# Transformer trunk with delta-rule recurrence, indexed attention and feed-forward layers

A Trainium2 kernel in Tile, and a series of changes to it. Each change is traced through the code, then its result is given.

`trunk` streams weight units from HBM by `nc.sync` DMAs into `wraw` tiles, splits them into `whi` and `wlo`, and forms most products with them in `mm3` from three matmuls into one PSUM tile. Tokens are handled as two ranges, A with 272 columns and B with 256, and the recurrence works on chunks of 32 columns with the heads in two 64-partition halves. Generators for `proj`, `prep`, `lmat`, `inverse`, `scan`, `bonus` and `post` are interleaved, most of them as chains, and the flags in `R.have` hold a chain back until what it needs has been issued. PSUM tiles come from the tags `acc` with four slots, `bg` with three and `ry` with one. Instructions on different engines are ordered by the tracked accesses to the tiles they share.

## The inputs

The reference program's inputs, by name, type and shape:

~~~text
x: float32 [1, 512, 1024]
meta: float32 [16, 1024]
norm_g: float32 [2, 3, 1024]
ffn_w_in: float32 [2, 2, 1024, 5632]
ffn_w_out: float32 [2, 2, 2816, 1024]
rk_mix: float32 [1, 6, 1024]
rk_w_r: float32 [1, 1024, 1024]
rk_w_k: float32 [1, 1024, 1024]
rk_w_v: float32 [1, 1024, 1024]
rk_w_o: float32 [1, 1024, 1024]
rk_w0: float32 [1, 1024]
rk_w1: float32 [1, 1024, 64]
rk_w2: float32 [1, 64, 1024]
rk_a0: float32 [1, 1024]
rk_a1: float32 [1, 1024, 64]
rk_a2: float32 [1, 64, 1024]
rk_g1: float32 [1, 1024, 160]
rk_g2: float32 [1, 160, 1024]
rk_k_k: float32 [1, 1024]
rk_k_a: float32 [1, 1024]
rk_r_k: float32 [1, 16, 64]
rk_lnx_g: float32 [1, 1024]
rk_lnx_b: float32 [1, 1024]
at_w_in: float32 [1, 1024, 2120]
at_q_g: float32 [1, 64]
at_k_g: float32 [1, 64]
at_w_o: float32 [1, 1024, 1024]
~~~

## The kernel

This version passes the check below. Parts that the changes do not touch are left out, as marked.

~~~python
import math
from contextlib import ExitStack, contextmanager
import numpy as np
import concourse.bass as bass
import concourse.tile as tile
from concourse import mybir
from concourse._compat import with_exitstack
F32 = mybir.dt.float32
F32R = mybir.dt.float32r
I32 = mybir.dt.int32
AF = mybir.ActivationFunctionType
OP = mybir.AluOpType
AX = mybir.AxisListType
D = 1024
DT = 8
T = 528
NMETA = 16
FF = 2816
FT = 22
NTOK = 512
A = (0, 272)
B = (272, 528)
QA = (16, 272)
QB = (272, 528)
EPS = 1e-6
BIG = 1e30
TOPK = 128
CH = 32
GROUPS = ((0, 6), (6, 12), (12, 18), (18, 22))
IDX_W = 584
KVQ_W = 512
NG, MIX, W0, A0, KK, KA, RK, LNG, LNB = 0, 48, 96, 104, 112, 120, 128, 136, 144
QG, OKA = 152, 154
NVEC = 162
EHALF = math.exp(-0.5)
UP = 17.0
FULL = {"pA": 2000.0, "pB": 1500.0, "f01a": 1500.0, "kvqA": 1500.0, "f10b": 1500.0, "f11a": 3000.0}
EVENTS_FIRST, EVENTS_EVERY = 9, 8
def blk(key, k, m):
    return (key, k, m * 128, (m + 1) * 128)
def first_tiles(f0, f1):
    return [(f, m) for f in range(f0, f0 + 3) for m in range(2)] + [(f, 2) for f in range(f0, f0 + 3)] + \
        [(f, m) for f in range(f0 + 3, f1) for m in range(3)]
# ... lines 44 to 58 left out
PHASE = [[[d] for d in range(6)] + [[6, 7]], [[0, 1]] + [[d] for d in range(2, 6)] + [[6, 7]]]
# ... lines 60 to 88 left out
def out_blocks():
    g2 = [[blk("g2", k, m) for k in range(2)] for m in range(DT)]
    s = [b for m in range(3) for b in g2[m]]
    for d in range(DT):
        s += g2[d + 3] if d + 3 < DT else []
        s += [blk("wo", d, m) for m in range(3)]
    return s + [blk("wo", d, m) for m in range(3, DT) for d in range(DT)]
def idx_blocks():
    return [("idx", d, g * 292, (g + 1) * 292) for g in range(2) for d in range(DT)]
def kvq_blocks():
    return [("kvq", d, g * KVQ_W, (g + 1) * KVQ_W) for g in range(3) for d in range(DT)]
def ao_blocks():
    return [blk("ao", d, m) for m in range(DT) for d in range(DT)]
STAGES = (("ffn", 0, 0), ("proj",), ("ffn", 0, 0), ("out",), ("proj",), ("ffn", 0, 1), ("out",), ("ffn", 1, 0),
# ... lines 103 to 117 left out
def unit_width(u):
    (_, _, c0, c1), at = u[-1]
    return at + c1 - c0
# ... lines 121 to 129 left out
class Weights:
    def __init__(self, nc, pool, wall, units, raw_bufs, bufs, ahead):
        self.nc, self.pool, self.wall, self.units = nc, pool, wall, units
        self.raw_bufs, self.bufs, self.ahead = raw_bufs, bufs, ahead
        self.flat = [(u, p) for u, unit in enumerate(units) for p in unit]
        self.start = 128 * np.concatenate([[0], np.cumsum([unit_width(u) for u in units])])
        self.pos = self.nraw = self.nhi = self.nlo = 0
        self.raw, self.hi, self.lo = {}, {}, {}
    def load(self):
        u = self.nraw
        self.nraw += 1
        n = unit_width(self.units[u])
        r = self.pool.tile([128, 1024], F32, name="wraw", bufs=self.raw_bufs)
        c0 = int(self.start[u])
        self.nc.sync.dma_start(r[:, :n], self.wall[c0:c0 + 128 * n].rearrange("(p n) -> p n", n=n))
        self.raw[u] = r[:, :n]
    def round(self, last):
        n = len(self.units)
        while self.nhi <= min(last, n - 1):
# ... lines 149 to 151 left out
            hi = self.pool.tile([128, 1024], F32R, name="whi", bufs=self.bufs)
# ... lines 153 to 155 left out
    def split(self, last):
        while self.nlo <= min(last, len(self.units) - 1):
# ... lines 158 to 160 left out
            lo = self.pool.tile([128, 1024], F32R, name="wlo", bufs=self.bufs)
# ... lines 162 to 164 left out
    def prefetch(self, n):
        if self.pos < len(self.flat):
            self.split(self.flat[self.pos][0] + n)
    def take(self, piece):
        u, (p, at) = self.flat[self.pos]
        assert p == piece, (self.pos, p, piece)
        self.split(u + self.ahead)
        if at >= 512:
            self.round(u + self.ahead + 1)
        self.pos += 1
        s = slice(at, at + piece[3] - piece[2])
        return self.hi[u][:, s], self.lo[u][:, s]
class Clock:
    PRICE = {"tensor": (2, 0.417), "vector": (75, 1.042), "scalar": (90, 0.834), "gpsimd": (90, 2.3)}
    SIGNAL, OWN = 250.0, 130.0
    DMA, DMA_ISSUE, DMA_BYTE = 2000.0, 60.0, 0.0031
    def __init__(self):
        self.t = dict.fromkeys((*self.PRICE, "sync", "dma"), 0.0)
        self.chain = self.table = None
        self.slot, self.seen, self.free, self.count, self.bufs = {}, {}, {}, {}, {}
    def tile(self, ap, bufs):
        x = ap.tensor
        k = self.count[x.tag] = self.count.get(x.tag, -1) + 1
        self.slot[x.name] = (x.tag, k % bufs)
        self.bufs[x.tag] = bufs
    def span(self, ap):
        row = ap.ap[0][0] or 1
        lo = ap.offset % row
        p = ap.offset // row
        return p, p + ap.ap[0][1], lo, lo + sum((n - 1) * s for s, n in ap.ap[1:]) + 1
    def when(self, engine, ap, write):
        name = ap.tensor.name
        slot = self.slot.get(name, name)
# ... lines 198 to 254 left out
    def __init__(self, engine, name, clock):
        self.engine, self.name, self.clock = engine, name, clock
    def __getattr__(self, key):
        f = getattr(self.engine, key)
        def call(*args, **kw):
            r = f(*args, **kw)
            self.clock.add(self.name, key, args, kw)
            return r
        return call
class Core:
    def __init__(self, nc, clock):
        for k in (*Clock.PRICE, "sync"):
            setattr(self, k, Timed(getattr(nc, k), k, clock))
class Pool:
    def __init__(self, pool, bufs, clock):
        self.pool, self.bufs, self.clock = pool, bufs, clock
    def tile(self, *args, **kw):
        t = self.pool.tile(*args, **kw)
        self.clock.tile(t, kw.get("bufs", self.bufs))
        return t
class Chain:
    def __init__(self, gen):
        self.gen, self.ready = gen, 0.0
class Lag:
    def __init__(self):
        self.queue = []
    def later(self, ticks, f):
        self.queue.append([ticks, f])
    def tick(self):
        now, keep = [], []
        for e in self.queue:
            e[0] -= 1
            (now if e[0] <= 0 else keep).append(e)
        self.queue = keep
        for _, f in now:
            f()
    def flush(self):
        while self.queue:
            self.tick()
class Split:
    def __init__(self, pool, n, r, name, bufs=1):
        self.t0 = r[0]
        self.hi = pool.tile([128, n, r[1] - r[0]], F32R, name=name + "_hi", bufs=bufs)
        self.lo = pool.tile([128, n, r[1] - r[0]], F32R, name=name + "_lo", bufs=bufs)
    def at(self, k, r):
        s = slice(r[0] - self.t0, r[1] - self.t0)
        return self.hi[:, k, s], self.lo[:, k, s]
CST = (("ident", 128), ("bd", 128), ("mask", 64), ("reset", 297), ("hsel", 2), ("causal", 128), ("cos", 80),
       ("sin", 80), ("expand", 1024))
CST_EXPAND = sum(w for k, w in CST if k != "expand")
def constants():
    c = {"ident": np.eye(128), "bd": np.kron(np.eye(2), np.ones((64, 64)))}
    s, t = np.arange(CH)[:, None], np.arange(CH)[None, :]
    c["mask"] = np.tile(np.concatenate([s < t, s <= t], 1), (4, 1))
    c["reset"] = np.tile((np.arange(297) % 33 != 0)[None, :], (128, 1))
# ... lines 310 to 316 left out
    ang = np.tile(pos[:, :, None].astype(np.float32) * inv.astype(np.float32), 2)
# ... lines 318 to 321 left out
def trunk(ctx, tc, wall, units, h0, vec, cstd, gqk, out, stop=None, gap=0.0, share=400.0, slack=200.0, fulls={}):
# ... lines 323 to 325 left out
    def tile_pool(name, bufs=1, **kw):
        with tc.tile_pool(name=name, bufs=bufs, **kw) as pool:
            yield Pool(pool, bufs, clock)
    consts = ctx.enter_context(tile_pool("consts"))
    wpool = ctx.enter_context(tile_pool("wpool"))
    work = ctx.enter_context(tile_pool("work", 2))
    psum = ctx.enter_context(tile_pool("psum", space=bass.MemoryType.PSUM))
    dram = ctx.enter_context(tile_pool("dram", space=bass.MemoryType.DRAM))
    ctx.enter_context(tc.manual_schedule())
    W = Weights(nc, wpool, wall, units, raw_bufs=4, bufs=4, ahead=2)
    h = consts.tile([128, DT, T], F32, name="h")
    def load_h(r, d0, d1):
        nc.sync.dma_start(h[:, d0:d1, r[0]:r[1]], h0[:, d0:d1, r[0]:r[1]])
# ... lines 339 to 345 left out
    vecs = consts.tile([128, NVEC], F32, name="vecs")
    nc.gpsimd.dma_start(vecs[:, :154], vec)
    cst = {}
    def load_constants(pool, *keys):
        c0 = 0
        for k, w in CST:
            if k in keys:
                cst[k] = pool.tile([128, w], F32, name=k)
                nc.gpsimd.dma_start(cst[k], cstd[:, c0:c0 + w])
            c0 += w
# ... lines 356 to 359 left out
    ones = consts.tile([128, 128], F32, name="ones")
    nc.vector.memset(ones, 1.0 / D)
    small = consts.tile([128, 4], F32, name="small")
# ... lines 363 to 365 left out
    def col(c):
        return vecs[:, c:c + 1]
    def bank():
        return psum.tile([128, 512], F32, name="acc", bufs=4)
    def bbank(tag="bg"):
        return psum.tile([128, 512], F32, name=tag, bufs={"bg": 3, "ry": 1}[tag])
    def mm3(p, w, x, first, last):
        nc.tensor.matmul(p, w[0], x[0], start=first, stop=False)
        nc.tensor.matmul(p, w[0], x[1], start=False, stop=False)
        nc.tensor.matmul(p, w[1], x[0], start=False, stop=last)
    def split(hi, lo, src):
        nc.scalar.activation(hi, src, AF.Copy)
        nc.vector.tensor_sub(lo, src, hi.bitcast(F32))
    def newton(y, x, it, a):
        nc.vector.tensor_scalar(it, x.bitcast(I32), 1, None, op0=OP.logical_shift_right)
        nc.vector.tensor_scalar(y.bitcast(I32), it, -1.0, 1597463007.0, op0=OP.mult, op1=OP.add)
        for _ in range(3):
            nc.vector.tensor_mul(a, x, y)
            nc.vector.scalar_tensor_tensor(a, a, -0.5, y, op0=OP.mult, op1=OP.mult)
            nc.vector.scalar_tensor_tensor(y, a, 1.5, y, op0=OP.add, op1=OP.mult)
    class Norm:
        def __init__(self, i):
            self.gcol = NG + 8 * i
            self.ss, self.last, self.rstd = {}, {}, {}
        def add(self, d, r, lag=None):
            n = r[1] - r[0]
            hs = h[:, d, r[0]:r[1]]
            def square():
                if d == 0 or d == DT - 1:
                    t = work.tile([128, 272], F32, name="last" if d else "ss", bufs=2)
                    (self.last if d else self.ss)[r] = t
                else:
                    t = work.tile([128, 272], F32, name="tb", bufs=4)
# ... lines 399 to 403 left out
        def stat(self, r, keep=True):
# ... lines 405 to 414 left out
            st = work.tile([128, 3, 4], F32, name="nst", bufs=1)
            it = work.tile([128, 4], I32, name="nsti", bufs=1)
# ... lines 417 to 420 left out
            def spread():
# ... lines 422 to 426 left out
                if keep:
                    self.rstd[r] = work.tile([128, 272], F32, name="rstd", bufs=2)
# ... lines 429 to 432 left out
            spread()
        def apply(self, d, r, dst):
            n = r[1] - r[0]
            nc.vector.scalar_tensor_tensor(dst, h[:, d, r[0]:r[1]], col(self.gcol + d), self.rstd[r][:, :n],
                                           op0=OP.mult, op1=OP.mult)
        def steps(self, X, r):
            n = r[1] - r[0]
            ts = {}
            for d in range(DT + 1):
                if d < DT:
                    ts[d] = work.tile([128, 288], F32, name="tb", bufs=4)
# ... lines 444 to 449 left out
        def gain(self, d, X, r):
            hi, lo = X.at(d, r)
            hs, g = h[:, d, r[0]:r[1]], col(self.gcol + d)
            nc.scalar.activation(hi, hs, AF.Copy, scale=g)
            nc.vector.scalar_tensor_tensor(lo, hs, g, hi.bitcast(F32), op0=OP.mult, op1=OP.subtract)
        def to(self, X, r):
            self.stat(r, keep=False)
            for _ in self.steps(X, r):
                pass
    def residual(m, r, p, c):
        s = slice(*r)
        nc.vector.scalar_tensor_tensor(h[:, m, s], p, c, h[:, m, s], op0=OP.mult, op1=OP.add)
    def ffn(l, j, r, X, HID, nxt=None, done=None, groups=(0, 4), norm=None):
# ... lines 463 to 465 left out
        def gate_up(pg, pu, f):
            g = work.tile([128, 288], F32, name="ta")
            t = work.tile([128, 288], F32, name="tb", bufs=4)
# ... lines 469 to 480 left out
        def finish(m, p, last):
            residual(m, r, p[:, :n], 0.5)
            if last and nxt:
                nxt.add(m, r, lag)
            if last and done:
                done(m, r)
# ... lines 487 to 549 left out
    def beside(*gens):
        chains.extend(Chain(g) for g in gens)
        return chains[-len(gens)]
    def step(c):
        clock.chain = c
        x = next(c.gen, "end")
# ... lines 556 to 581 left out
    def drain():
        stuck = []
        while chains:
            c = min((c for c in chains if c not in stuck), key=lambda c: c.ready)
            clock.t["tensor"] = max(clock.t["tensor"], c.ready)
            stuck = [] if step(c) else stuck + [c]
    def early(main, norm, r, at=12, X=None, start=0):
        steps = spread = None
        own = Chain(None)
        def mine(f, *a):
            clock.chain = own
            x = f(*a)
            clock.chain = None
            return x
# ... lines 596 to 610 left out
    class Range:
        def __init__(self, r):
# ... lines 613 to 616 left out
            self.have = set()
            self.parts = [(0, 8, 32), (8, 9, 16)] if self.pad else [(0, 8, 32)]
            self.L, self.T = {}, {}
    hnlast = consts.tile([128, DT, 1], F32, name="hnlast")
    def chunks(ap):
        return ap.rearrange("p (c t) -> p c t", t=CH)
    def proj(R, norm, sp, core, XB):
        r, n, pad, nch = R.r, R.n, R.pad, R.nch
        n0 = n - pad
        hn2 = [core.tile([128, 4, 1 + 288], F32, name="ynat", bufs=2) for _ in range(2)]
        hn = [hn2[d // 4][:, d % 4] for d in range(DT)]
        for i in range(2):
            if pad:
                nc.gpsimd.memset(hn2[i][:, :, 0:1], 0.0)
                nc.gpsimd.memset(hn2[i][:, :, 1 + n0:1 + n], 0.0)
            else:
                nc.vector.tensor_copy(hn2[i][:, :, 0:1], hnlast[:, 4 * i:4 * i + 4])
        if r not in norm.rstd:
            spread = norm.stat(r)
            W.prefetch(1)
            spread()
        xx = [core.tile([128, 4, 288], F32, name="bu", bufs=2) for _ in range(2)]
        if pad:
            for i in range(2):
                nc.gpsimd.memset(xx[i][:, :, n0:n], 0.0)
        xm, late = {}, []
        def mix(i, d):
            x = work.tile([128, 288], F32, name="tb", bufs=4)
            nc.vector.scalar_tensor_tensor(x[:, :n], xx[d // 4][:, d % 4, :n], col(MIX + 8 * i + d),
                                           hn[d][:, 1:1 + n], op0=OP.mult, op1=OP.add)
            hi = sp.tile([128, 288], F32R, name="xm_hi", bufs=XB)
            lo = sp.tile([128, 288], F32R, name="xm_lo", bufs=XB)
            def make():
                nc.scalar.activation(hi[:, :n], x[:, :n], AF.Copy)
                nc.gpsimd.tensor_tensor(lo[:, :n], x[:, :n], hi[:, :n].bitcast(F32), op=OP.subtract)
                xm[i, d] = (hi[:, :n], lo[:, :n])
            if late:
                late.pop()()
            late.append(make)
        queue = [(i, d) for i in (2, 1, 4, 3, 0, 5) for d in range(DT)]
        free = [XB]
        def mixes(k):
            while k and queue and free[0]:
                i, d = queue.pop(0)
                if i == 2:
                    norm.apply(d, r, hn[d][:, 1:1 + n0])
                    nc.vector.tensor_sub(xx[d // 4][:, d % 4, :n0], hn[d][:, 0:n0], hn[d][:, 1:1 + n0])
                mix(i, d)
                if i == 2 and pad:
                    nc.vector.tensor_copy(hnlast[:, d], hn[d][:, n0:n0 + 1])
                free[0] -= 1
                k -= 1
        def need(i, d):
            while (i, d) not in xm:
                if free[0] and queue:
                    mixes(1)
                else:
                    late.pop()()
            return xm[i, d]
        R.AR = core.tile([128, DT, 9, 2, CH], F32, name="AR")
        R.BKV = core.tile([128, DT, 9, 3, CH], F32, name="BKV")
        pa_ = core.tile([128, 2, DT, 297], F32, name="gm")
        R.P = pa_[:, 0].rearrange("p m (c t) -> p m c t", t=33)
        R.a = pa_[:, 1]
        R.sg = core.tile([128, 2, 288], F32, name="sg")
        nc.gpsimd.memset(R.P[:, :, :, 0:1], 0.0)
        lhi = sp.tile([128, 288], F32R, name="lhi")
        llo = sp.tile([128, 288], F32R, name="llo")
        mixes(3)
        def evac(key, m, p):
            dst = R.AR[:, m, :nch, 1] if key == "wr" else R.BKV[:, m, :nch, 1 if key == "wk" else 2]
            nc.scalar.activation(dst, chunks(p), AF.Copy)
            R.have.add((key, m))
        def lora_end(p):
            lf = work.tile([128, 288], F32, name="ta")
            nc.scalar.activation(lf[0:64, :n], p[0:64, :n], AF.Tanh)
            nc.scalar.activation(lf[64:128, :n], p[64:128, :n], AF.Copy)
            split(lhi[:, :n], llo[:, :n], lf[:, :n])
        def decay(m):
            w = W.take(blk("wa2", 0, m))
            pw, pa = bbank(), bbank()
            for i, (v, x) in enumerate(((w[0], lhi), (w[0], llo), (w[1], lhi))):
                for p, s in ((pw, slice(0, 64)), (pa, slice(64, 128))):
                    nc.tensor.matmul(p[:, :n], v[s], x[s, :n], start=i == 0, stop=i == 2)
            y = R.P[:, m].rearrange("p c t -> p (c t)")[:, :33 * nch]
            nc.scalar.activation(R.P[:, m, :nch, 1:33], chunks(pw[:, :n]), AF.Sigmoid, bias=col(W0 + m))
            nc.scalar.activation(R.a[:, m, :n], pa[:, :n], AF.Sigmoid, bias=col(A0 + m))
            nc.vector.tensor_tensor_scan(y, cst["reset"][:, :33 * nch], y, 0.0, op0=OP.mult, op1=OP.add)
        def powers(kind, i):
            ms = slice(4 * i, 4 * i + 4)
            if kind == "E":
                for m in range(4 * i, 4 * i + 4):
                    nc.scalar.activation(R.BKV[:, m, :nch, 0], R.P[:, m, :nch, 1:33], AF.Exp, bias=up, scale=EHALF)
            else:
                nc.scalar.activation(R.P[:, ms, :nch], R.P[:, ms, :nch], AF.Sigmoid, bias=down, scale=-EHALF)
                R.have |= {("P", m) for m in range(4 * i, 4 * i + 4)}
        mixof = {"wk": 2, "lw": 1, "la": 4, "wv": 3, "wr": 0}
        ps, pl, pg = {}, None, None
        for kind, *st in proj_steps():
            if kind == "d":
# ... lines 717 to 720 left out
                mixes(len(ds))
                for m, p in enumerate(ps, 4 * g):
                    for d in ds:
                        w = W.take(blk(key, d, m))
                        yield p[:, :n], *w, *x[d - ds[0]]
                        mm3(p[:, :n], w, x[d - ds[0]], d == 0, d == DT - 1)
                    if ds[-1] == DT - 1:
                        evac(key, m, p[:, :n])
                free[0] += g * len(ds)
                mixes(g * len(ds))
                yield
            elif kind == "lora":
                key, d = st
                if pl is None:
                    pl = bbank("ry")
                mm3(pl[:, :n], W.take(blk(key, d, 0)), need(mixof[key], d), st == ["lw", 0], st == ["la", DT - 1])
                free[0] += 1
                mixes(1)
                if st == ["la", DT - 1]:
                    lora_end(pl)
                yield
            elif kind == "wa2":
                decay(st[0])
                yield
            elif kind in "EP":
                powers(kind, st[0])
            else:
                d = st[0]
                pg = pg or (bank(), bank())
                x = need(5, d)
                for m in range(2):
                    mm3(pg[m][:, :n], W.take(blk("g1", d, m)), x, d == 0, d == DT - 1)
                free[0] += 1
                mixes(1)
                if d == DT - 1:
                    for i, k in ((0, 128), (1, 64)):
                        sg = R.sg[:k, i, :n]
                        nc.scalar.activation(sg, pg[i][:k, :n], AF.Sigmoid)
                yield
        R.have.add("all")
    def prep(R, core):
        n, nch = R.n, R.nch
        q = 96 if R.pad else 128
        nq = n // q
        expand = core.tile([128, 1024], F32, name="prod")
        nc.sync.dma_start(expand[:16], cstd[:16, CST_EXPAND:])
        def pieces(m, p):
            k3 = R.BKV[:, m, :nch, 1]
            b3 = R.BKV[:, m, :nch, 0]
            a = R.a[:, m, :n]
            kk = work.tile([128, 288], F32, name="pa", bufs=1)[:, :n]
            t = work.tile([128, 288], F32, name="pb", bufs=1)[:, :n]
            kc, tk = chunks(kk), chunks(t)
            P = R.P[:, m, :nch, 1:33]
            nc.scalar.activation(t, a, AF.Identity, bias=col(OKA + m), scale=col(KA + m))
            nc.vector.scalar_tensor_tensor(kc, k3, col(KK + m), chunks(p[:, :n]), op0=OP.mult, op1=OP.mult)
            nc.vector.scalar_tensor_tensor(R.AR[:, m, :nch, 0], kc, -1.0, R.P[:, m, :nch, 0:32],
                                           op0=OP.mult, op1=OP.mult)
            nc.gpsimd.tensor_tensor(kk, kk, a, op=OP.mult)
            z = work.tile([128, 288], F32, name="pz", bufs=1)[:, :n]
# ... lines 781 to 783 left out
            nc.vector.scalar_tensor_tensor(b3, chunks(z), 2.0, b3, op0=OP.subtract, op1=OP.mult)
            nc.scalar.activation(R.PC[:, :8, m, 0], R.P[:, m, :8, 32], AF.Copy, scale=math.exp(UP))
            if R.pad:
                nc.scalar.activation(R.PC[:, 8:9, m, 0], R.P[:, m, 8:9, 32 - R.pad], AF.Copy, scale=math.exp(UP))
            nc.vector.scalar_tensor_tensor(k3, tk, -1.0, b3, op0=OP.mult, op1=OP.mult)
            nc.vector.scalar_tensor_tensor(b3, kc, -1.0, b3, op0=OP.mult, op1=OP.mult)
            yield -500
        def squares(m):
            t = work.tile([128, 288], F32, name="pa" if m % 2 else "pb", bufs=1)[:, :n]
            nc.scalar.activation(chunks(t), R.BKV[:, m, :nch, 1], AF.Square, scale=col(KK + m))
            return t
        pss = bbank()
        pv = pss[:, :nq * 16].rearrange("p (q h) -> p q h", h=16)
        t = squares(0)
        for m in range(DT):
            nxt = squares(m + 1) if m < DT - 1 else None
            yield 0 if m else 3000
            for i in range(nq):
                nc.tensor.matmul(pv[:q, i, 2 * m:2 * m + 2], t[:, i * q:(i + 1) * q], cst["hsel"],
                                 start=True, stop=True)
            t = nxt
        ss = work.tile([128, 3, 16], F32, name="kss", bufs=1)[:q, :nq]
        rn = work.tile([128, 3, 16], F32, name="krn", bufs=1)[:q, :nq]
        nc.vector.tensor_scalar(ss, pv[:q], 1e-24, None, op0=OP.max)
        it = work.tile([128, 3, 16], I32, name="kri", bufs=1)[:q, :nq]
        a2 = work.tile([128, 3, 16], F32, name="kra", bufs=1)[:q, :nq]
        newton(rn, ss, it, a2)
        yield 0
        prt = bbank()
        for i in range(nq):
            nc.tensor.transpose(prt[:16, i * q:(i + 1) * q], rn[:, i], ident[:q, :q])
        rt = core.tile([128, 288], F32, name="rs")[:16]
        nc.scalar.activation(rt[:, :n], prt[:16, :n], AF.Copy)
        yield 0
        for m in range(DT + 1):
            if m < DT:
                while ("P", m) not in R.have:
                    yield None
                ahead = bbank()
                nc.tensor.matmul(ahead[:, :n], expand[:16, m * 128:(m + 1) * 128], rt[:, :n], start=True, stop=True)
            if m:
                yield from pieces(m - 1, p)
            p = ahead
        for m in range(DT):
            while ("wr", m) not in R.have:
                yield None
            r3 = R.AR[:, m, :nch, 1]
            nc.vector.tensor_mul(r3, r3, R.P[:, m, :nch, 1:33])
            if m % 2:
                yield -500
    def lmat(R, core):
        R.G = core.tile([128, 9, DT, 64], F32, name="gm")
        for c in range(R.nch):
            yield "bg", R.BKV[:, :, c], R.AR[:, :, c]
            p = bbank()
            pv = p.rearrange("p (m t) -> p m t", t=64)
            for m in range(DT):
                for s in (slice(0, 64), slice(64, 128)):
                    nc.tensor.matmul(pv[s, m], R.BKV[s, m, c, 0:2], R.AR[s, m, c], start=True, stop=True)
            nc.vector.tensor_mul(R.G[:, c], pv, mask[:, None, :].to_broadcast([128, DT, 64]))
            i, (c0, c1, _) = next(x for x in enumerate(R.parts) if c < x[1][1])
            if c == c0:
                R.L[i], R.T[i] = (dram.tile([2, c1 - c0, 8, CH, CH], F32, name=f"{n}{c1 - c0}") for n in "LT")
                done = c0
            if c == c1 - 1 or c % 2 == 0:
                for par in range(2):
                    nc.gpsimd.dma_start(R.L[i][par, done - c0:c + 1 - c0].rearrange("c q s t -> s (c q) t"),
                                      R.G[64 * par:64 * par + 32, done:c + 1, :, 0:32]
                                      .rearrange("s c q t -> s (c q) t"))
                done = c + 1
            if c == c1 - 1:
                R.have.add(("L", i))
    def inverse(R, core):
        def load(i):
            c0, c1, nt = R.parts[i]
            k = 16 * (c1 - c0)
            if nt == CH:
                L = core.tile([128, CH, CH], F32, name="ynat", bufs=2)
            else:
                L = work.tile([128, 288], F32, name="pz", bufs=1)[:, :nt * nt].rearrange("p (s t) -> p s t", t=nt)
            nc.gpsimd.dma_start(L[:k], R.L[i].rearrange("p c q s t -> (p c q) s t")[:, :nt, :nt])
            return L
        def there(i):
            yield 5000
            R.have.add(("T", i))
        nxt = None
        for i, (c0, c1, nt) in enumerate(R.parts):
            while ("L", i) not in R.have:
                yield None
            L = nxt or load(i)
            k = 16 * (c1 - c0)
            pr = core.tile([128, 1024], F32, name="prod")
            if nt == CH:
                TT = core.tile([128, CH, CH], F32, name="ynat", bufs=2)
            else:
                TT = pr[:, 512:512 + nt * nt].rearrange("p (s t) -> p s t", t=nt)
# ... lines 880 to 883 left out
            for t in range(nt - 1):
                a, b = t + 1, nt - 1 - t
                pv = pr[:k, :a * b].rearrange("p (a b) -> p a b", b=b)
                dst = TT[:k, 0:t + 1, t + 1:nt]
                nc.vector.tensor_tensor(pv, TT[:k, 0:t + 1, t:t + 1].to_broadcast([k, a, b]),
                                        L[:k, t:t + 1, t + 1:nt].to_broadcast([k, a, b]), op=OP.mult)
                nc.vector.tensor_add(dst, dst, pv)
                ns += 150 + 2.1 * a * b
# ... lines 892 to 895 left out
            nc.gpsimd.dma_start(R.T[i].rearrange("p c q s t -> (p c q) s t")[:, :nt, :nt], TT[:k])
            for n0, n1 in ((c0, c0 + 1), (c0 + 1, c1)):
                for par in range(2):
                    if n0 < n1:
                        nc.gpsimd.dma_start(R.G[64 * par:64 * par + nt, n0:n1, :, 0:nt]
                                          .rearrange("s c q t -> s (c q) t"),
                                          R.T[i][par, n0 - c0:n1 - c0, :, :nt, :nt].rearrange("c q s t -> s (c q) t"))
            beside(there(i))
        R.have.add("inverse")
    def scan(R, core, S):
        def tiles():
            bu = core.tile([128, 2, DT, 64], F32, name="bu", bufs=2)
            return bu[:, 0], bu[:, 1]
        def transposes(c, half, bkn, uv):
            ms = slice(4 * half, 4 * half + 4)
            yield "bg", R.BKV[:, ms, c]
            p = bbank()
            pv = p.rearrange("p (m j) -> p m j", j=128)
            for m in range(4):
                nc.tensor.transpose(pv[0:96, m], R.BKV[:, 4 * half + m, c], ident)
            nc.scalar.activation(bkn[0:64, ms], pv[0:64, :, 0:64], AF.Copy)
            nc.scalar.activation(bkn[64:128, ms], pv[0:64, :, 64:128], AF.Copy)
            nc.scalar.activation(uv[32:64, ms], pv[64:96, :, 0:64], AF.Copy)
            nc.scalar.activation(uv[96:128, ms], pv[64:96, :, 64:128], AF.Copy)
        nxt = tiles()
        for half in range(2):
            yield from transposes(0, half, *nxt)
        ynat = None
        for c in range(R.nch):
            bkn, uv = nxt
            more = c + 1 < R.nch
            while ("T", next(i for i, x in enumerate(R.parts) if c < x[1])) not in R.have:
                yield None
            yield "ry", S, R.G[:, c], uv
            ry = bbank("ry")
            rv = ry.rearrange("p (m i) -> p m i", i=64)
            for m in range(DT):
                for o in (0, 64):
                    nc.tensor.matmul(rv[o:o + 64, m], R.AR[o:o + 64, m, c], S[o:o + 64, m],
                                     start=m == 0, stop=False, skip_group_check=True)
            for m in range(DT):
                for o in (0, 64):
                    nc.tensor.matmul(rv[o:o + 32, m], R.G[o + 32:o + 64, c, m, 0:32], uv[o + 32:o + 64, m],
                                     start=False, stop=True, skip_group_check=True)
            rs = core.tile([128, DT, 64], F32, name="rs")
            nc.scalar.activation(rs[0:32], rv[0:32], AF.Copy)
            nc.vector.tensor_copy(rs[64:96], rv[64:96])
            if more:
                nxt = tiles()
                yield from transposes(c + 1, 0, *nxt)
            if c % 4 == 3 or not more:
                while "inverse" not in R.have:
                    yield None
                beside(bonus(R, c - c % 4, c % 4 + 1))
            yield "bg", rs
            u = bbank()
            u3 = u.rearrange("p (m i) -> p m i", i=64)
            for m in range(DT):
                for o in (0, 64):
                    nc.tensor.matmul(u3[o:o + 32, m], R.G[o:o + 32, c, m, 0:32], rs[o:o + 32, m],
                                     start=True, stop=True)
            nc.scalar.activation(uv[0:32], u3[0:32], AF.Copy)
            nc.vector.tensor_copy(uv[64:96], u3[64:96])
            if more:
                yield from transposes(c + 1, 1, *nxt)
            yield ry, uv
            def state():
                sp_ = bbank()
                s3 = sp_.rearrange("p (m i) -> p m i", i=64)
                for m in range(DT):
                    for o in (0, 64):
                        nc.tensor.matmul(s3[o:o + 64, m], bkn[o:o + 64, m], uv[o:o + 64, m], start=True, stop=True)
                nc.vector.tensor_add(S, S, s3)
                nc.vector.tensor_mul(S, S, R.PC[:, c].to_broadcast([128, DT, 64]))
            if more:
                yield "bg", bkn, uv
                state()
            for m in range(DT):
                for o in (0, 64):
                    nc.tensor.matmul(rv[o:o + 64, m], R.G[o:o + 64, c, m], uv[o:o + 64, m],
                                     start=False, stop=True, skip_group_check=True)
            if not more and R.r == A:
                yield "bg", bkn, uv
                state()
            q = c % 4
            if q == 0:
                ynat = core.tile([128, 16, 64], F32, name="ynat", bufs=2)
            yv = ynat.rearrange("p (m o) i -> p m o i", o=2)
            for o in (0, 64):
                nc.scalar.activation(yv[32 * q:32 * q + 32, :, o // 64], rv[o + 32:o + 64], AF.Copy)
            yield 0
            if q == 3 or not more:
                posts = post(R, core, ynat, c - q, q + 1)
                if more:
                    beside(posts)
                else:
                    yield from posts
    def bonus(R, c0, k):
        n = CH * k
        def rk(m):
            both = work.tile([128, 288], F32, name="pb" if m % 4 else "pa", bufs=1)
            ts = both[:, :128], both[:, 128:256]
            for j, t in enumerate(ts):
                nc.gpsimd.tensor_tensor(chunks(t[:, :n]), R.AR[:, m + j, c0:c0 + k, 1],
                                        R.BKV[:, m + j, c0:c0 + k, 1], op=OP.mult)
                nc.scalar.activation(t[:, :n], t[:, :n], AF.Identity, scale=col(RK + m + j))
            return ts
        t = rk(0)
        for m in range(0, DT, 2):
            yield "bg", t[0][:, :n], t[1][:, :n]
            p = bbank()
            for j in range(2):
                nc.tensor.matmul(p[:, j * 128:j * 128 + n], bd, t[j][:, :n], start=True, stop=True)
            if m + 2 < DT:
                t = rk(m + 2)
            for j in range(2):
                nc.vector.tensor_tensor(R.AR[:, m + j, c0:c0 + k, 1], chunks(p[:, j * 128:j * 128 + n]),
                                        R.BKV[:, m + j, c0:c0 + k, 2], op=OP.mult)
        R.have.add(("bonus", c0))
    def post(R, core, y, c0, k):
        n = CH * k
        st = work.tile([128, 4, 16], F32, name="st", bufs=1)
        it = work.tile([128, 16], I32, name="sti", bufs=1)
        sq = core.tile([128, 16, 64], F32, name="prod")
        mu, va, rs, tt = (st[:n, i] for i in range(4))
        b3 = lambda ap: ap.unsqueeze(2).to_broadcast([n, 16, 64])
        nc.vector.tensor_reduce(mu, y[:n], axis=AX.X, op=OP.add)
        nc.vector.tensor_scalar(mu, mu, 1.0 / 64, None, op0=OP.mult)
        nc.vector.tensor_sub(y[:n], y[:n], b3(mu))
        nc.scalar.activation(sq[:n], y[:n], AF.Square)
        yield 0
        nc.vector.tensor_reduce(va, sq[:n], axis=AX.X, op=OP.add)
        nc.vector.tensor_scalar(va, va, 1.0 / 64, 64e-5, op0=OP.mult, op1=OP.add)
        newton(rs, va, it[:n], tt)
        yield 0
        nc.vector.tensor_mul(y[:n], y[:n], b3(rs))
        while ("bonus", c0) not in R.have:
            yield None
        yield 0
        for m0 in range(0, DT, 4):
            yield "bg", y[:n]
            p = bbank()
            pq = p.rearrange("p (m t) -> p m t", t=128)
            for m in range(m0, m0 + 4):
                nc.tensor.transpose(pq[:, m - m0, :n], y[:n].rearrange("p (m o) i -> p m (o i)", o=2)[:, m],
                                    ident[:n, :n])
            for m in range(m0, m0 + 4):
                z = R.AR[:, m, c0:c0 + k, 1]
                nc.vector.scalar_tensor_tensor(z, chunks(pq[:, m - m0, :n]), col(LNG + m), z,
                                               op0=OP.mult, op1=OP.add)
    def core_work(R, core, S):
        def first():
            while ("wk", DT - 1) not in R.have:
                yield None
            R.PC = core.tile([128, 9, DT, 1], F32, name="PC")
# ... lines 1051 to 1054 left out
        def second():
            while ("L", 0) not in R.have:
                yield None
            yield from scan(R, core, S)
        beside(second(), first(), inverse(R, core))
    def outproj(R, sp, nxt):
        n, pad, r = R.n, R.pad, R.r
        shi = sp.tile([128, 2, 288], F32R, name="lhi")
        slo = sp.tile([128, 2, 288], F32R, name="llo")
# ... lines 1064 to 1071 left out
        def gate(m):
# ... lines 1073 to 1077 left out
            t = work.tile([128, 288], F32, name="tb", bufs=4)
            nc.vector.scalar_tensor_tensor(chunks(t[:, :n]), R.AR[:, m, :R.nch, 1], col(LNB + m),
                                           chunks(p[:, :n]), op0=OP.add, op1=OP.mult)
            hi = sp.tile([128, 288], F32R, name="o_hi", bufs=8)
            lo = sp.tile([128, 288], F32R, name="o_lo", bufs=8)
            split(hi[:, :n], lo[:, :n], t[:, :n])
            xs[m] = (hi[:, :n], lo[:, :n])
        def end(m, p):
            residual(m, r, p[:, :n - pad], 1.0)
            nxt.add(m, r)
# ... lines 1088 to 1106 left out
    def first(main):
        for i, c in enumerate(main):
            if i % 4 == 0 and 4 <= i // 4 < 4 + DT:
                norms[0].add(i // 4 - 4, B)
            yield c
    def ffn_stage(l, j, r, nxt, name, other=None):
        with tile_pool(name) as sp:
            X = Split(sp, DT, r, "x")
            HID = Split(sp, 6, r, "hid")
# ... lines 1116 to 1127 left out
    with tile_pool("core") as core:
        S = core.tile([128, DT, 64], F32, name="S")
        nc.gpsimd.memset(S, 0.0)
        RA, RB = Range(A), Range(B)
        ffn_stage(0, 0, A, norms[1], "f00a", other=(norms[0], B))
        core_work(RA, core, S)
        with tile_pool("pA") as sp:
# ... lines 1135 to 1137 left out
        with tile_pool("oA") as sp:
            run(early(outproj(RA, sp, norms[2]), norms[1], B))
        core_work(RB, core, S)
        with tile_pool("pB") as sp:
# ... lines 1142 to 1144 left out
        with tile_pool("oB") as sp:
            run(early(outproj(RB, sp, norms[2]), norms[3], A))
    xq = ctx.enter_context(tile_pool("xq"))
    hid = ctx.enter_context(tile_pool("hid"))
    at = ctx.enter_context(tile_pool("at"))
    XS = {}
    def x_of(r, name):
        def make():
            XS[name] = Split(xq, DT, r, name)
            return XS[name]
        return make
    def hid_of(r):
        return Split(hid, 6, r, "hid")
# ... lines 1158 to 1163 left out
    TOK = [(0, 16), (16, 144), (144, 272), (272, 400), (400, 528)]
    load_constants(at, "causal", "cos", "sin")
    gb = at.tile([128, 2, 64], F32, name="gb")
    nc.gpsimd.dma_start(gb, gqk.rearrange("(o a) b -> o a b", o=1).broadcast_to([128, 2, 64]))
    turns = {}
    for q in ("cos", "sin"):
        turns[2, q] = cst[q].rearrange("p (i e) -> p i e", e=16)
        for w in range(2):
            turns[w, q] = at.tile([128, 5, 16], F32, name=f"{q}{w}")
            nc.vector.tensor_tensor(turns[w, q], turns[2, q], gb[:, w:w + 1, 0:16].to_broadcast([128, 5, 16]),
                                    op=OP.mult)
    kT = at.tile([128, 4, T], F32, name="kT")
    V = at.tile([128, 5, 256], F32, name="V")
    kiT = at.tile([128, T], F32, name="kiT")
    qiT = {}
    wi = at.tile([128, 4, 8], F32, name="wi")
    qT = {}
    have = set()
    def rope(x, nh, k, i, which):
# ... lines 1183 to 1185 left out
        t = work.tile([128, 288], F32, name="pa", bufs=1)
# ... lines 1187 to 1215 left out
    def idx_heads(i, QI):
# ... lines 1217 to 1225 left out
        if i:
# ... lines 1227 to 1231 left out
            qiT[i - 1] = at.tile([128, 4, 128], F32, name=f"qiT{i % 2}")
            nc.scalar.activation(qiT[i - 1], pv, AF.Copy)
    def segments(Wd):
        return [(0, Wd)] if Wd <= 512 else [(0, Wd // 2), (Wd // 2, Wd)]
    bias = {}
    def select(i):
        Wd = 144 + 128 * i
        sc = at.tile([128, T], F32, name="sc", bufs=1)
        rel = at.tile([128, T], F32, name="rel", bufs=1)
# ... lines 1241 to 1257 left out
        wk = at.tile([128, T], F32, name="rel", bufs=1)
        m8 = at.tile([128, 8], F32, name="m8", bufs=1)
# ... lines 1260 to 1264 left out
        b = at.tile([128, T], F32, name=f"bias{i % 2}")
# ... lines 1266 to 1269 left out
    def heads(g, xs):
        nh, which = (8, 0) if g else (4, 1)
        nt = len(xs)
        st = at.tile([128, 3, 24], F32, name="qst", bufs=1)
        it = at.tile([128, 24], I32, name="qsti", bufs=1)
# ... lines 1275 to 1278 left out
        for j, (i, x) in enumerate(xs.items()):
            k = TOK[i][1] - TOK[i][0]
            sq = at.tile([128, 512], F32, name="qsq", bufs=1)
# ... lines 1282 to 1287 left out
        for j, (i, x) in enumerate(xs.items()):
# ... lines 1289 to 1293 left out
            if g:
# ... lines 1295 to 1299 left out
                if i not in qT:
                    qT[i] = at.tile([128, DT, 128], F32, name=f"qT{i % 2}")
# ... lines 1302 to 1304 left out
            else:
                kd = at.tile([128, 4, 2, 64], F32, name="kd", bufs=2)
# ... lines 1307 to 1313 left out
    def kvq(X, toks):
        for g in range(3):
# ... lines 1316 to 1327 left out
            for i in tl:
                k = TOK[i][1] - TOK[i][0]
                xs[i] = at.tile([128, 512], F32, name="q", bufs=4) if g else at.tile([128, 256], F32, name="k", bufs=3)
# ... lines 1331 to 1336 left out
    def attend(i, XO):
# ... lines 1338 to 1340 left out
        sm = at.tile([128, 16], F32, name="sm", bufs=1)
        pr, pt, po = {}, {}, {}
        def logits(c):
            g = c // 2
            mn = {}
            for o in (0, 1):
                pr[2 * c + o] = at.tile([128, T], F32, name="pr", bufs=4)
                mn[o] = at.tile([128, 2], F32, name="mn", bufs=4)
# ... lines 1349 to 1365 left out
        def divide(hh):
            r = sm[:, hh:hh + 1]
            nc.vector.reciprocal(r, r)
            nc.vector.tensor_scalar(pr[hh][:, :Wd], pr[hh][:, :Wd], r, None, op0=OP.mult)
        def turn(hh):
            if hh % 4 == 0:
                pt[hh // 4] = at.tile([128, 5, 4, 128], F32, name="pt", bufs=1)
# ... lines 1373 to 1426 left out
    def chain(*gs):
        for g in gs:
            yield from g
    def write(m, r):
        if m % 2:
            nc.sync.dma_start(out[:, m - 1:m + 1, r[0] - 16:r[1] - 16], h[:, m - 1:m + 1, r[0]:r[1]])
    XO = {}
# ... lines 1434 to 1442 left out
    def heads_chain():
        for _ in range(3):
            while not hs:
                yield None
            yield from hs[0]
            hs.pop(0)
    def tiles_of(toks, name):
        t = xq.tile([128, 3, 640], F32, name=name)
        return {i: t[:, j] for j, i in enumerate(toks)}
    QI = tiles_of((1, 2, 0), "xb_hi")
# ... lines 1453 to 1460 left out
    QI = tiles_of((3, 4), "xa_hi")
# ... lines 1462 to 1468 left out
    X = x_of(QB, "xa")()
    run(ao(XO[QB], QB, norms[5], X))
    run(ffn(1, 1, QB, X, hid_of(QB), None, done=write, norm=norms[5]))
def lay_out(i):
    f = {k: np.asarray(v) for k, v in i.items()}
    def cols(a):
        return a.reshape(-1, DT, 128).transpose(2, 0, 1).reshape(128, -1)
    def qk_gain(a):
        return np.tile(np.concatenate([np.ones(16, np.float32), a[0, 16:]]), 2)[:, None]
    def pad(a, rows, width, c0=0):
        z = np.zeros((rows, width), np.float32)
        z[:a.shape[0], c0:c0 + a.shape[1]] = a
        return z
# ... lines 1482 to 1504 left out
def kernel(**inputs):
# ... lines 1506 to 1511 left out
    ap = {k: nc.dram_tensor(k, v.shape, F32, kind="ExternalInput").ap() for k, v in arrays.items()}
    out = nc.dram_tensor("out", (128, DT, NTOK), F32, kind="ExternalOutput").ap()
# ... lines 1514 to 1519 left out
~~~

## The check

Each version is built for the chip and then run in the instruction-level simulator with its race detector on. The run must end, and the outputs must be finite and agree with the reference within bounds. A version can fail by a data race (a PSUM bank conflict among them), a semaphore race, a deadlock, NaN or inf, wrong values, a read of memory that it has not written, or a refusal by the build. The simulator fills memory that was never written with NaN and refuses most reads of bytes that still belong to an earlier tile. Tile gives a tile its slot at its first write; tiles of one tag take their slots in the order in which the code first writes them, while other ready work may be reordered; a deadlock over slots is found when the kernel is built.

## Change 1, to the kernel above

~~~diff
--- before.py
+++ after.py
@@ -695,9 +695,9 @@
         def decay(m):
             w = W.take(blk("wa2", 0, m))
             pw, pa = bbank(), bbank()
-            for i, (v, x) in enumerate(((w[0], lhi), (w[0], llo), (w[1], lhi))):
+            for i, (wi_, x) in enumerate(((w[0], lhi), (w[0], llo), (w[1], lhi))):
                 for p, s in ((pw, slice(0, 64)), (pa, slice(64, 128))):
-                    nc.tensor.matmul(p[:, :n], v[s], x[s, :n], start=i == 0, stop=i == 2)
+                    nc.tensor.matmul(p[:, :n], wi_[s], x[s, :n], start=i == 0, stop=i == 2)
             y = R.P[:, m].rearrange("p c t -> p (c t)")[:, :33 * nch]
             nc.scalar.activation(R.P[:, m, :nch, 1:33], chunks(pw[:, :n]), AF.Sigmoid, bias=col(W0 + m))
             nc.scalar.activation(R.a[:, m, :n], pa[:, :n], AF.Sigmoid, bias=col(A0 + m))
@@ -831,15 +831,16 @@
             nc.vector.tensor_mul(r3, r3, R.P[:, m, :nch, 1:33])
             if m % 2:
                 yield -500
+    QUARTERS = [(m, o, o if m < 4 else 64 - o) for m in (0, 1, 4, 2, 5, 3, 6, 7) for o in (0, 64)]
     def lmat(R, core):
         R.G = core.tile([128, 9, DT, 64], F32, name="gm")
         for c in range(R.nch):
             yield "bg", R.BKV[:, :, c], R.AR[:, :, c]
             p = bbank()
             pv = p.rearrange("p (m t) -> p m t", t=64)
-            for m in range(DT):
-                for s in (slice(0, 64), slice(64, 128)):
-                    nc.tensor.matmul(pv[s, m], R.BKV[s, m, c, 0:2], R.AR[s, m, c], start=True, stop=True)
+            for m, o, q in QUARTERS:
+                nc.tensor.matmul(pv[q:q + 64, m], R.BKV[o:o + 64, m, c, 0:2], R.AR[o:o + 64, m, c],
+                                 start=True, stop=True)
             nc.vector.tensor_mul(R.G[:, c], pv, mask[:, None, :].to_broadcast([128, DT, 64]))
             i, (c0, c1, _) = next(x for x in enumerate(R.parts) if c < x[1][1])
             if c == c0:
@@ -913,10 +914,10 @@
             pv = p.rearrange("p (m j) -> p m j", j=128)
             for m in range(4):
                 nc.tensor.transpose(pv[0:96, m], R.BKV[:, 4 * half + m, c], ident)
-            nc.scalar.activation(bkn[0:64, ms], pv[0:64, :, 0:64], AF.Copy)
-            nc.scalar.activation(bkn[64:128, ms], pv[0:64, :, 64:128], AF.Copy)
-            nc.scalar.activation(uv[32:64, ms], pv[64:96, :, 0:64], AF.Copy)
-            nc.scalar.activation(uv[96:128, ms], pv[64:96, :, 64:128], AF.Copy)
+            for o in (0, 64):
+                q = o if half == 0 else 64 - o
+                nc.scalar.activation(bkn[q:q + 64, ms], pv[0:64, :, o:o + 64], AF.Copy)
+                nc.scalar.activation(uv[q + 32:q + 64, ms], pv[64:96, :, o:o + 64], AF.Copy)
         nxt = tiles()
         for half in range(2):
             yield from transposes(0, half, *nxt)
@@ -929,10 +930,9 @@
             yield "ry", S, R.G[:, c], uv
             ry = bbank("ry")
             rv = ry.rearrange("p (m i) -> p m i", i=64)
-            for m in range(DT):
-                for o in (0, 64):
-                    nc.tensor.matmul(rv[o:o + 64, m], R.AR[o:o + 64, m, c], S[o:o + 64, m],
-                                     start=m == 0, stop=False, skip_group_check=True)
+            for m, o, q in QUARTERS:
+                nc.tensor.matmul(rv[q:q + 64, m], R.AR[o:o + 64, m, c], S[o:o + 64, m],
+                                 start=m == 0, stop=False, skip_group_check=True)
             for m in range(DT):
                 for o in (0, 64):
                     nc.tensor.matmul(rv[o:o + 32, m], R.G[o + 32:o + 64, c, m, 0:32], uv[o + 32:o + 64, m],
@@ -958,31 +958,32 @@
             nc.vector.tensor_copy(uv[64:96], u3[64:96])
             if more:
                 yield from transposes(c + 1, 1, *nxt)
+            last_s = None
             yield ry, uv
-            def state():
+            if more or R.r == A:
+                yield "bg", bkn, uv
                 sp_ = bbank()
                 s3 = sp_.rearrange("p (m i) -> p m i", i=64)
-                for m in range(DT):
-                    for o in (0, 64):
-                        nc.tensor.matmul(s3[o:o + 64, m], bkn[o:o + 64, m], uv[o:o + 64, m], start=True, stop=True)
-                nc.vector.tensor_add(S, S, s3)
-                nc.vector.tensor_mul(S, S, R.PC[:, c].to_broadcast([128, DT, 64]))
+                def last_s():
+                    for m, o, q in QUARTERS:
+                        nc.tensor.matmul(s3[o:o + 64, m], bkn[q:q + 64, m], uv[q:q + 64, m], start=True, stop=True)
+                    nc.vector.tensor_add(S, S, s3)
+                    nc.vector.tensor_mul(S, S, R.PC[:, c].to_broadcast([128, DT, 64]))
             if more:
-                yield "bg", bkn, uv
-                state()
+                last_s()
             for m in range(DT):
                 for o in (0, 64):
                     nc.tensor.matmul(rv[o:o + 64, m], R.G[o:o + 64, c, m], uv[o:o + 64, m],
                                      start=False, stop=True, skip_group_check=True)
-            if not more and R.r == A:
-                yield "bg", bkn, uv
-                state()
+            if not more and last_s:
+                last_s()
             q = c % 4
             if q == 0:
                 ynat = core.tile([128, 16, 64], F32, name="ynat", bufs=2)
-            yv = ynat.rearrange("p (m o) i -> p m o i", o=2)
             for o in (0, 64):
-                nc.scalar.activation(yv[32 * q:32 * q + 32, :, o // 64], rv[o + 32:o + 64], AF.Copy)
+                yv = bass.AP(ynat.tensor, ynat.offset + o, [ynat.ap[0], [576 - 2 * o, 2], [128, 4], [1, 64]])
+                nc.scalar.activation(yv[32 * q:32 * q + 32], rv[o + 32:o + 64].rearrange("p (h m) i -> p h m i", h=2),
+                                     AF.Copy)
             yield 0
             if q == 3 or not more:
                 posts = post(R, core, ynat, c - q, q + 1)
~~~

The change swaps the two 64-partition halves for m of 4 and above in lmat and scan through QUARTERS, writes ynat through a hand-built pattern, and turns state into last_s. Two things are to be checked: whether every writer and reader of R.G, rv, rs, bkn and uv places each head in the same half, and whether yv puts each head at the ynat columns that post reads.

`QUARTERS` gives q = o for m below 4 and q = 64 - o from 4 on. lmat writes `pv[q:q + 64, m]`, `transposes` uses the same q, `inverse` returns each half of R.G by `64 * par`, rs and u stay within a half, and last_s reads half q and writes s3 at o, where S lies. The halves agree. In yv, half 0 starts at column 0 and steps 576 = 4 * 128 + 64; half 64 starts at 64 and steps 448 to 512. Those are the columns post takes.

The order of the matmuls decides. In lmat, triple (1, 64, 64) contracts SBUF partitions 64-127 into `pv[64:128, 1]`. The next, (4, 0, 64), contracts partitions 0-63 into `pv[64:128, 4]`. Two row tiles write one bank on the same quadrants, 64 columns each, and nothing makes the second wait for the first: both are TensorE instructions.

The Trainium skill's PSUM page says that different row tiles may not access one bank at the same time and that software must order them. rv and s3 repeat the fault, but scan waits for `("L", 0)`, which lmat adds later. The writes race in lmat.

Verdict: it fails with a data race.

Result: the version failed with a data race.

~~~text
PsumBankConflict: PSUM bank conflict (core 0): PE WRITE(bg_4656) and the earlier PE WRITE(bg_4656) both use PSUM bank 6, partitions 64-95, and nothing orders them: the earlier instruction is PE instruction #2733 and engine PE is only synchronized with PE instructions through #2657. PSUM collision: two Tensor Engine matmuls from different row tiles (stationary operands at SBUF partitions 64 and 0, tiling mode 64x64) write the same PSUM bank quadrant (partitions 64-127 and 64-127) without ordering. The PE array runs different row tiles of one tiling mode concurrently; on trn2 this is NRT error 1004 (PSUM_COLLISION) at 4 or more fp32 columns per matmul and silently wrong sums at 1-2 columns. Order the two with a semaphore wait, or put them on different banks. (neuron-cc's scheduler fences such pairs, in a pass concourse does not run; Tile serializes the accesses to each PSUM bank.)
[cut]
~~~

## Change 2, to the kernel above

~~~diff
--- before.py
+++ after.py
@@ -659,11 +659,11 @@
             while k and queue and free[0]:
                 i, d = queue.pop(0)
                 if i == 2:
-                    norm.apply(d, r, hn[d][:, 1:1 + n0])
-                    nc.vector.tensor_sub(xx[d // 4][:, d % 4, :n0], hn[d][:, 0:n0], hn[d][:, 1:1 + n0])
+                    norm.apply(d, r, hn[d][:, 1 + pad:1 + n])
+                    nc.vector.tensor_sub(xx[d // 4][:, d % 4, :n], hn[d][:, 0:n], hn[d][:, 1:1 + n])
                 mix(i, d)
                 if i == 2 and pad:
-                    nc.vector.tensor_copy(hnlast[:, d], hn[d][:, n0:n0 + 1])
+                    nc.vector.tensor_copy(hnlast[:, d], hn[d][:, n:n + 1])
                 free[0] -= 1
                 k -= 1
         def need(i, d):
@@ -695,9 +695,9 @@
         def decay(m):
             w = W.take(blk("wa2", 0, m))
             pw, pa = bbank(), bbank()
-            for i, (v, x) in enumerate(((w[0], lhi), (w[0], llo), (w[1], lhi))):
-                for p, s in ((pw, slice(0, 64)), (pa, slice(64, 128))):
-                    nc.tensor.matmul(p[:, :n], v[s], x[s, :n], start=i == 0, stop=i == 2)
+            for p, s0 in ((pw, 0), (pa, 64)):
+                s = slice(s0, s0 + 64)
+                mm3(p[:, :n], (w[0][s], w[1][s]), (lhi[s, :n], llo[s, :n]), True, True)
             y = R.P[:, m].rearrange("p c t -> p (c t)")[:, :33 * nch]
             nc.scalar.activation(R.P[:, m, :nch, 1:33], chunks(pw[:, :n]), AF.Sigmoid, bias=col(W0 + m))
             nc.scalar.activation(R.a[:, m, :n], pa[:, :n], AF.Sigmoid, bias=col(A0 + m))
@@ -748,8 +748,9 @@
                 d = st[0]
                 pg = pg or (bank(), bank())
                 x = need(5, d)
-                for m in range(2):
-                    mm3(pg[m][:, :n], W.take(blk("g1", d, m)), x, d == 0, d == DT - 1)
+                for m, k in ((0, 128), (1, 32)):
+                    w = W.take(blk("g1", d, m))
+                    mm3(pg[m][:k, :n], (w[0][:, :k], w[1][:, :k]), x, d == 0, d == DT - 1)
                 free[0] += 1
                 mixes(1)
                 if d == DT - 1:
@@ -958,25 +959,23 @@
             nc.vector.tensor_copy(uv[64:96], u3[64:96])
             if more:
                 yield from transposes(c + 1, 1, *nxt)
-            yield ry, uv
-            def state():
-                sp_ = bbank()
-                s3 = sp_.rearrange("p (m i) -> p m i", i=64)
-                for m in range(DT):
-                    for o in (0, 64):
-                        nc.tensor.matmul(s3[o:o + 64, m], bkn[o:o + 64, m], uv[o:o + 64, m], start=True, stop=True)
-                nc.vector.tensor_add(S, S, s3)
-                nc.vector.tensor_mul(S, S, R.PC[:, c].to_broadcast([128, DT, 64]))
-            if more:
-                yield "bg", bkn, uv
-                state()
-            for m in range(DT):
-                for o in (0, 64):
-                    nc.tensor.matmul(rv[o:o + 64, m], R.G[o:o + 64, c, m], uv[o:o + 64, m],
-                                     start=False, stop=True, skip_group_check=True)
-            if not more and R.r == A:
-                yield "bg", bkn, uv
-                state()
+            for step in (0, 1) if more else (1, 0):
+                if step:
+                    yield ry, uv
+                    for m in range(DT):
+                        for o in (0, 64):
+                            nc.tensor.matmul(rv[o + 32:o + 64, m], R.G[o:o + 64, c, m, 32:64], uv[o:o + 64, m],
+                                             start=False, stop=True, skip_group_check=True)
+                elif more or R.r == A:
+                    yield "bg", bkn, uv
+                    sp_ = bbank()
+                    s3 = sp_.rearrange("p (m i) -> p m i", i=64)
+                    for m in range(DT):
+                        for o in (0, 64):
+                            nc.tensor.matmul(s3[o:o + 64, m], bkn[o:o + 64, m], uv[o:o + 64, m],
+                                             start=True, stop=True)
+                    nc.vector.tensor_add(S, S, s3)
+                    nc.vector.tensor_mul(S, S, R.PC[:, c].to_broadcast([128, DT, 64]))
             q = c % 4
             if q == 0:
                 ynat = core.tile([128, 16, 64], F32, name="ynat", bufs=2)
~~~

The change shifts the normed columns of hn by pad, narrows the second g1 product to 32 rows, regroups decay by output, and reorders and narrows the end of scan. Two things are to be checked: whether every column of hn that tensor_sub and mix read has been written, and whether every row of pg[1] that the Sigmoid into R.sg reads has been written.

For range A, 272 tokens take nine chunks of 32, so n is 288, pad is 16 and n0 is 272. Each hn2 tile has 289 columns per d. One memset writes column 0, another writes `1 + n0:1 + n`, columns 273 to 288, and `norm.apply` now writes `1 + pad:1 + n`, columns 17 to 288. No instruction writes columns 1 to 16 of the tile. `tensor_sub` reads `hn[d][:, 0:n]` and `hn[d][:, 1:1 + n]`, and mix reads the latter again, so all three accesses cover those 16 columns.

pg[1] receives products on `pg[m][:k, :n]` with k = 32, rows 0 to 31. The Sigmoid pair `(1, 64)` reads rows 0 to 63, so rows 32 to 63 are unwritten too: a second fault.

The hn fault is met first. `mixes(3)` pops (2, 0) before any product is issued, and its `tensor_sub` directly follows `norm.apply`. The g1 step needs i = 5, which stands last in the queue. That first `tensor_sub` reads unwritten columns.

Verdict: it reads memory that it has not written, or goes out of bounds.

Result: the version read memory that it had not written, or went out of bounds.

~~~text
RuntimeError: Attempt to read data for sbuf tensor ynat_2543 (id: 307) accessed memory that's partially uninitialized
~~~

## Change 3, to the kernel above

~~~diff
--- before.py
+++ after.py
@@ -695,9 +695,9 @@
         def decay(m):
             w = W.take(blk("wa2", 0, m))
             pw, pa = bbank(), bbank()
-            for i, (v, x) in enumerate(((w[0], lhi), (w[0], llo), (w[1], lhi))):
-                for p, s in ((pw, slice(0, 64)), (pa, slice(64, 128))):
-                    nc.tensor.matmul(p[:, :n], v[s], x[s, :n], start=i == 0, stop=i == 2)
+            for p, s0 in ((pw, 0), (pa, 64)):
+                s = slice(s0, s0 + 64)
+                mm3(p[:, :n], (w[0][s], w[1][s]), (lhi[s, :n], llo[s, :n]), True, True)
             y = R.P[:, m].rearrange("p c t -> p (c t)")[:, :33 * nch]
             nc.scalar.activation(R.P[:, m, :nch, 1:33], chunks(pw[:, :n]), AF.Sigmoid, bias=col(W0 + m))
             nc.scalar.activation(R.a[:, m, :n], pa[:, :n], AF.Sigmoid, bias=col(A0 + m))
@@ -958,25 +958,23 @@
             nc.vector.tensor_copy(uv[64:96], u3[64:96])
             if more:
                 yield from transposes(c + 1, 1, *nxt)
-            yield ry, uv
-            def state():
-                sp_ = bbank()
-                s3 = sp_.rearrange("p (m i) -> p m i", i=64)
-                for m in range(DT):
-                    for o in (0, 64):
-                        nc.tensor.matmul(s3[o:o + 64, m], bkn[o:o + 64, m], uv[o:o + 64, m], start=True, stop=True)
-                nc.vector.tensor_add(S, S, s3)
-                nc.vector.tensor_mul(S, S, R.PC[:, c].to_broadcast([128, DT, 64]))
-            if more:
-                yield "bg", bkn, uv
-                state()
-            for m in range(DT):
-                for o in (0, 64):
-                    nc.tensor.matmul(rv[o:o + 64, m], R.G[o:o + 64, c, m], uv[o:o + 64, m],
-                                     start=False, stop=True, skip_group_check=True)
-            if not more and R.r == A:
-                yield "bg", bkn, uv
-                state()
+            for step in (0, 1) if more else (1, 0):
+                if step:
+                    yield ry, uv
+                    for m in range(DT):
+                        for o in (0, 64):
+                            nc.tensor.matmul(rv[o + 32:o + 64, m], R.G[o:o + 64, c, m, 32:64], uv[o:o + 64, m],
+                                             start=False, stop=True, skip_group_check=True)
+                elif more or R.r == A:
+                    yield "bg", bkn, uv
+                    sp_ = bbank()
+                    s3 = sp_.rearrange("p (m i) -> p m i", i=64)
+                    for m in range(DT):
+                        for o in (0, 64):
+                            nc.tensor.matmul(s3[o:o + 64, m], bkn[o:o + 64, m], uv[o:o + 64, m],
+                                             start=True, stop=True)
+                    nc.vector.tensor_add(S, S, s3)
+                    nc.vector.tensor_mul(S, S, R.PC[:, c].to_broadcast([128, DT, 64]))
             q = c % 4
             if q == 0:
                 ynat = core.tile([128, 16, 64], F32, name="ynat", bufs=2)
~~~

The change makes decay call mm3 per output, keeps the state update before the last rv products except in the last chunk, with `yield ry, uv` now behind it, and restricts those products to rows o + 32 to o + 64. Two things are to be checked: whether no later instruction needs the rows of rv no longer written, and whether updating S before those products leaves each output with the state it needs.

Of rv, rs takes rows 0 to 31 and 64 to 95 before u is computed, and the copies into ynat take `rv[o + 32:o + 64]` after the late products. With `R.G[o:o + 64, c, m, 32:64]` as stationary operand, column 32 + j lands on row o + 32 + j, where the full product put it. The AR-by-S products covered all 64 rows of each half, so `start=False` adds there. Rows o to o + 31 have no reader after rs, and the next chunk takes a new `ry` tile started at m == 0.

S itself is an operand of rv only in those AR-by-S products, issued at the top of the chunk; through rs it also reaches uv, which is complete before either step. The late products read R.G and uv. With more chunks, (0, 1) updates S, and the following chunk reads it after `tensor_mul`; in the last chunk (1, 0) runs the products first, then updates S only for A, which B's scan inherits. The local name `step` hides nothing that scan calls.

In decay, mm3 issues `w[0]` by lhi, `w[0]` by llo and `w[1]` by lhi, started on the first and stopped on the third; pw and pa are separate banks. Every sum keeps its terms.

Verdict: it passes the check.

Result: the version passed the check.
